# Earlier turn of the small vectors (and the SiLU of the conditioning vectors), through another PSUM bank

A Trainium2 kernel in raw Bass, reviewed for correctness before it was run.

## The reference

~~~python
import math
import jax, jax.numpy as jnp
from jax import lax
import numpy as np
D_MODEL = 2048
BATCH = 1
SEQ = 256
DEPTH = 1
N_BRANCHES = 3
POOL_WINDOWS = (2, 4, 8, 16)
N_POOL_GROUPS = 4
POOL_DIM = D_MODEL // 2
POOL_GROUP_DIM = POOL_DIM // N_POOL_GROUPS
CONV_DIM = D_MODEL // 2
CONV_WIDTH = 3
N_HEADS = 8
HEAD_DIM = 128
N_KV_HEADS = 2
GROUP = N_HEADS // N_KV_HEADS
ATTN_DIM = N_HEADS * HEAD_DIM
IDX_HEADS = 16
IDX_DIM = 64
TOPK_MAX = 256
Q_BLOCK = 128
NUM_BUCKETS = 32
MAX_EXACT = NUM_BUCKETS // 2
MAX_DISTANCE = 128
BRANCH_DIM = D_MODEL // 2
MLP_HIDDEN = 4 * D_MODEL
NORM_EPS = 1e-6
IN_SPLITS = (POOL_DIM, CONV_DIM, CONV_DIM, CONV_DIM, ATTN_DIM, N_KV_HEADS * HEAD_DIM,
             N_KV_HEADS * HEAD_DIM, IDX_HEADS * IDX_DIM, IDX_DIM, IDX_HEADS)
IN_WIDTH = sum(IN_SPLITS)
def _split_points():
    pts, acc = [], 0
    for w in IN_SPLITS[:-1]:
        acc += w
        pts.append(acc)
    return pts
def rmsnorm(x, g):
    xf = x.astype(jnp.float32)
    y = xf * lax.rsqrt(jnp.mean(jnp.square(xf), axis=-1, keepdims=True) + NORM_EPS)
    return (y * g.astype(jnp.float32)).astype(x.dtype)
def t5_bucket(dist):
    n = jnp.maximum(dist, 0)
    nf = jnp.maximum(n, 1).astype(jnp.float32)
    large = MAX_EXACT + (jnp.log(nf / MAX_EXACT) / math.log(MAX_DISTANCE / MAX_EXACT)
                         * (NUM_BUCKETS - MAX_EXACT)).astype(jnp.int32)
    large = jnp.minimum(large, NUM_BUCKETS - 1)
    return jnp.where(n < MAX_EXACT, n, large)
def pool_mixer(u, pool_w, pool_scale):
    B, S, _ = u.shape
    ug = u.astype(jnp.float32).reshape(B, S, N_POOL_GROUPS, POOL_GROUP_DIM)
    c0 = jnp.concatenate([jnp.zeros((B, 1, N_POOL_GROUPS, POOL_GROUP_DIM), jnp.float32),
                          jnp.cumsum(ug, axis=1)], axis=1)
    t = jnp.arange(S)
    win = jnp.array(POOL_WINDOWS, jnp.int32)
    lo = jnp.maximum(t[:, None] + 1 - win[None, :], 0)
    g_ar = jnp.arange(N_POOL_GROUPS)[None, :]
    window_sum = c0[:, 1:] - c0[:, lo, g_ar]
    cnt = (t[:, None] + 1 - lo).astype(jnp.float32)[None, :, :, None]
    d = window_sum / cnt - ug
    y = jnp.einsum('bsgc,gcd->bsgd', d, pool_w.astype(jnp.float32))
    return (y.reshape(B, S, POOL_DIM) * pool_scale.astype(jnp.float32)).astype(u.dtype)
def conv_mixer(u, gate_c, gate_b, conv_w):
    z = gate_c * u
    y = lax.conv_general_dilated(z, conv_w[:, None, :], window_strides=(1,),
                                 padding=[(CONV_WIDTH - 1, 0)],
                                 dimension_numbers=('NWC', 'WIO', 'NWC'),
                                 feature_group_count=CONV_DIM)
    return gate_b * y
def sparse_attention(q, k, v, q_idx, k_idx, w_idx, rel_bias):
    B, S = q.shape[0], q.shape[1]
    topk = min(TOPK_MAX, S // 4)
    nblk = S // Q_BLOCK
    key_pos = jnp.arange(S)
    k_idx32 = k_idx.astype(jnp.float32)
    table = rel_bias.astype(jnp.float32)
    def to_blocks(a):
        return jnp.moveaxis(a.reshape((B, nblk, Q_BLOCK) + a.shape[2:]), 1, 0)
    def block_fn(args):
        qb, qib, wb, blk = args
        q_pos = blk * Q_BLOCK + jnp.arange(Q_BLOCK)
        dots = jnp.einsum('bthd,bsd->bths', qib.astype(jnp.float32), k_idx32)
        score = jnp.einsum('bth,bths->bts', wb.astype(jnp.float32) * IDX_HEADS ** -0.5,
                           jax.nn.relu(dots))
        causal = key_pos[None, :] <= q_pos[:, None]
        score = jnp.where(causal[None], score, -jnp.inf)
        _, idx = lax.top_k(score, topk)
        k_sel = jax.vmap(lambda kb, ib: kb[ib])(k, idx)
        v_sel = jax.vmap(lambda vb, ib: vb[ib])(v, idx)
        qg = qb.reshape(B, Q_BLOCK, N_KV_HEADS, GROUP, HEAD_DIM).astype(jnp.float32)
        logits = jnp.einsum('btgrd,btkgd->btgrk', qg, k_sel.astype(jnp.float32)) * HEAD_DIM ** -0.5
        dist = q_pos[None, :, None] - idx
        bias = table[t5_bucket(dist)]
        bias = bias.reshape(B, Q_BLOCK, topk, N_KV_HEADS, GROUP).transpose(0, 1, 3, 4, 2)
        logits = jnp.where((dist >= 0)[:, :, None, None, :], logits + bias, -jnp.inf)
        p = jax.nn.softmax(logits, axis=-1)
        o = jnp.einsum('btgrk,btkgd->btgrd', p, v_sel.astype(jnp.float32))
        return o.reshape(B, Q_BLOCK, ATTN_DIM).astype(q.dtype)
    out = lax.map(block_fn, (to_blocks(q), to_blocks(q_idx), to_blocks(w_idx),
                             jnp.arange(nblk, dtype=jnp.int32)))
    return jnp.moveaxis(out, 0, 1).reshape(B, S, ATTN_DIM)
def first_inputs(seed: int = 0) -> dict:
    key = jax.random.key(seed)
    ks = jax.random.split(key, 13)
    def nrm(k, shape, scale):
        return jax.random.normal(k, shape, jnp.float32) * scale
    return {
        'x': nrm(ks[0], (BATCH, SEQ, D_MODEL), 1.0),
        'norm_gains': 1.0 + nrm(ks[1], (DEPTH, 4, D_MODEL), 0.05),
        'w_in': nrm(ks[2], (DEPTH, D_MODEL, IN_WIDTH), D_MODEL ** -0.5),
        'pool_w': nrm(ks[3], (DEPTH, N_POOL_GROUPS, POOL_GROUP_DIM, POOL_GROUP_DIM), POOL_GROUP_DIM ** -0.5),
        'pool_scale': 1.0 + nrm(ks[4], (DEPTH, POOL_DIM), 0.05),
        'conv_w': nrm(ks[5], (DEPTH, CONV_WIDTH, CONV_DIM), CONV_WIDTH ** -0.5),
        'rel_bias': nrm(ks[6], (NUM_BUCKETS, N_HEADS), 0.5),
        'w_branch': nrm(ks[7], (DEPTH, N_BRANCHES, BRANCH_DIM, D_MODEL), BRANCH_DIM ** -0.5),
        'w_gate': nrm(ks[8], (DEPTH, D_MODEL, N_BRANCHES * D_MODEL), D_MODEL ** -0.5),
        'b_gate': nrm(ks[9], (DEPTH, N_BRANCHES, D_MODEL), 0.1),
        'w_out': nrm(ks[10], (DEPTH, D_MODEL, D_MODEL), D_MODEL ** -0.5),
        'w_up': nrm(ks[11], (DEPTH, D_MODEL, MLP_HIDDEN), D_MODEL ** -0.5),
        'w_down': nrm(ks[12], (DEPTH, MLP_HIDDEN, D_MODEL), MLP_HIDDEN ** -0.5),
    }
def first_block(x, norm_gains, w_in, pool_w, pool_scale, conv_w, rel_bias, w_branch,
              w_gate, b_gate, w_out, w_up, w_down):
    B, S, D = x.shape
    pts = _split_points()
    for l in range(DEPTH):
        g = norm_gains[l]
        h = rmsnorm(x, g[0])
        proj = h @ w_in[l]
        (u_pool, u_conv, c_gate, b_gate_conv, q, k, v, qi, ki, wi) = jnp.split(proj, pts, axis=-1)
        y_pool = pool_mixer(u_pool, pool_w[l], pool_scale[l])
        y_conv = conv_mixer(u_conv, c_gate, b_gate_conv, conv_w[l])
        y_attn = sparse_attention(q.reshape(B, S, N_HEADS, HEAD_DIM),
                                  k.reshape(B, S, N_KV_HEADS, HEAD_DIM),
                                  v.reshape(B, S, N_KV_HEADS, HEAD_DIM),
                                  qi.reshape(B, S, IDX_HEADS, IDX_DIM), ki, wi, rel_bias)
        branches = jnp.stack([y_pool, y_conv, y_attn], axis=2)
        up = jnp.einsum('bsnc,ncd->bsnd', branches, w_branch[l])
        gates = jax.nn.sigmoid((h @ w_gate[l]).reshape(B, S, N_BRANCHES, D) + b_gate[l])
        mixed = jnp.sum(gates * up, axis=2) @ w_out[l]
        x = x + rmsnorm(mixed, g[1])
        h = rmsnorm(x, g[2])
        m = jnp.square(jax.nn.relu(h @ w_up[l])) @ w_down[l]
        x = x + rmsnorm(m, g[3])
    return x
CTX_LEN = 256
GRID_W = 64
ATT_W = (3 * D_MODEL) // 4
N_Q_HEADS = ATT_W // HEAD_DIM
N_KV_HEADS_2 = 4
Q_PER_KV = N_Q_HEADS // N_KV_HEADS_2
KV_W = N_KV_HEADS_2 * HEAD_DIM
FNET_W = D_MODEL // 4
N_FNET_GROUPS = 4
FNET_GROUP = FNET_W // N_FNET_GROUPS
ROPE_THETA = 10000.0
ROPE_AXIS_DIM = HEAD_DIM // 2
ROPE_NFREQ = ROPE_AXIS_DIM // 2
EPS = 1e-6
OFF_Q = 0
OFF_K = OFF_Q + ATT_W
OFF_V = OFF_K + KV_W
OFF_ZA = OFF_V + KV_W
OFF_UB = OFF_ZA + ATT_W
OFF_ZB = OFF_UB + FNET_W
OFF_GA = OFF_ZB + FNET_W
OFF_GB = OFF_GA + D_MODEL
IN_W = OFF_GB + D_MODEL
R_ZA = 0
R_UB = OFF_UB - OFF_ZA
R_ZB = OFF_ZB - OFF_ZA
R_GA = OFF_GA - OFF_ZA
R_GB = OFF_GB - OFF_ZA
def _rmsnorm(x, g):
    xf = x.astype(jnp.float32)
    y = xf * lax.rsqrt(jnp.mean(xf * xf, axis=-1, keepdims=True) + EPS)
    return (y * g.astype(jnp.float32)).astype(x.dtype)
def _modulate(h, shift, scale):
    return h * (1 + scale) + shift
def _heads(p, lo, n_heads):
    b, n, _ = p.shape
    return p[..., lo:lo + n_heads * HEAD_DIM].reshape(b, n, n_heads, HEAD_DIM)
def _axial_rope_tables(n_tokens):
    rows = n_tokens // GRID_W
    row_pos = jnp.repeat(jnp.arange(rows, dtype=jnp.float32), GRID_W)
    col_pos = jnp.tile(jnp.arange(GRID_W, dtype=jnp.float32), rows)
    inv = ROPE_THETA ** (-jnp.arange(ROPE_NFREQ, dtype=jnp.float32) / ROPE_NFREQ)
    ang = jnp.stack([row_pos[:, None] * inv, col_pos[:, None] * inv], axis=1)
    return jnp.cos(ang), jnp.sin(ang)
def _rope(x, cos, sin):
    b, n, h, _ = x.shape
    xf = x.astype(jnp.float32).reshape(b, n, h, 2, 2, ROPE_NFREQ)
    x1, x2 = xf[..., 0, :], xf[..., 1, :]
    cc, ss = cos[None, :, None], sin[None, :, None]
    out = jnp.stack([x1 * cc - x2 * ss, x2 * cc + x1 * ss], axis=-2)
    return out.reshape(b, n, h, HEAD_DIM).astype(x.dtype)
def _attention(q, k, v):
    b, n = q.shape[:2]
    nblk = n // Q_BLOCK
    qb = q.reshape(b, nblk, Q_BLOCK, N_KV_HEADS_2, Q_PER_KV, HEAD_DIM).transpose(1, 0, 2, 3, 4, 5)
    def block(qi):
        s = jnp.einsum('bqhgd,bkhd->bhgqk', qi, k, preferred_element_type=jnp.float32)
        w = jax.nn.softmax(s, axis=-1).astype(v.dtype)
        return jnp.einsum('bhgqk,bkhd->bqhgd', w, v)
    o = lax.map(block, qb)
    return o.transpose(1, 0, 2, 3, 4, 5).reshape(b, n, ATT_W)
def _fourier_mix(u):
    b, n, _ = u.shape
    ug = u.astype(jnp.float32).reshape(b, n, N_FNET_GROUPS, FNET_GROUP)
    y = jnp.fft.fftn(ug, axes=(1, 3), norm="ortho").real
    return y.reshape(b, n, FNET_W).astype(u.dtype)
def _merge(p_rest, attn, w_pa, w_pb, w_o):
    z_a = p_rest[..., R_ZA:R_UB]
    u_b = p_rest[..., R_UB:R_ZB]
    z_b = p_rest[..., R_ZB:R_GA]
    g_a = jax.nn.sigmoid(p_rest[..., R_GA:R_GB])
    g_b = jax.nn.sigmoid(p_rest[..., R_GB:])
    y_a = (attn * jax.nn.silu(z_a)) @ w_pa
    y_b = (_fourier_mix(u_b) * jax.nn.silu(z_b)) @ w_pb
    return (g_a * y_a + g_b * y_b) @ w_o
def second_inputs(seed: int = 0) -> dict:
    key = jax.random.key(seed)
    ks = jax.random.split(key, 16)
    f32 = jnp.float32
    nrm = lambda k, shape, s: jax.random.normal(k, shape, f32) * s
    return {
        "x": nrm(ks[0], (BATCH, SEQ, D_MODEL), 1.0),
        "c": nrm(ks[1], (BATCH, D_MODEL), 1.0),
        "ctx": nrm(ks[2], (BATCH, CTX_LEN, D_MODEL), 1.0),
        "c_ctx": nrm(ks[3], (D_MODEL,), 1.0),
        "w_ada": nrm(ks[4], (DEPTH, D_MODEL, 3 * D_MODEL), D_MODEL ** -0.5),
        "b_ada": nrm(ks[5], (DEPTH, 3 * D_MODEL), 0.01),
        "norm_g": 1.0 + nrm(ks[6], (DEPTH, D_MODEL), 0.01),
        "w_in": nrm(ks[7], (DEPTH, D_MODEL, IN_W), D_MODEL ** -0.5),
        "q_norm_g": 1.0 + nrm(ks[8], (DEPTH, HEAD_DIM), 0.01),
        "k_norm_g": 1.0 + nrm(ks[9], (DEPTH, HEAD_DIM), 0.01),
        "w_proj_a": nrm(ks[10], (DEPTH, ATT_W, D_MODEL), ATT_W ** -0.5),
        "w_proj_b": nrm(ks[11], (DEPTH, FNET_W, D_MODEL), FNET_W ** -0.5),
        "w_out": nrm(ks[12], (DEPTH, D_MODEL, D_MODEL), D_MODEL ** -0.5),
        "final_g": 1.0 + nrm(ks[13], (D_MODEL,), 0.01),
    }
def second_block(x, c, ctx, c_ctx, w_ada, b_ada, norm_g, w_in, q_norm_g, k_norm_g,
              w_proj_a, w_proj_b, w_out, final_g):
    n_lat = x.shape[1]
    cos, sin = _axial_rope_tables(n_lat)
    q_scale = HEAD_DIM ** -0.5
    silu_c = jax.nn.silu(c)
    silu_cc = jax.nn.silu(c_ctx)
    xs, cs = x, ctx
    for l in range(DEPTH):
        last = l == DEPTH - 1
        w_l = w_in[l]
        shift, scale, gate = jnp.split(silu_c @ w_ada[l] + b_ada[l], 3, axis=-1)
        shift_c, scale_c, gate_c = jnp.split(silu_cc @ w_ada[l] + b_ada[l], 3, axis=-1)
        h = _modulate(_rmsnorm(xs, norm_g[l]), shift[:, None], scale[:, None])
        hc = _modulate(_rmsnorm(cs, norm_g[l]), shift_c, scale_c)
        pc_kv = hc @ w_l[:, OFF_K:OFF_ZA]
        kc = _rmsnorm(_heads(pc_kv, 0, N_KV_HEADS_2), k_norm_g[l])
        vc = _heads(pc_kv, KV_W, N_KV_HEADS_2)
        p = h @ w_l
        q = _rope(_rmsnorm(_heads(p, OFF_Q, N_Q_HEADS), q_norm_g[l]), cos, sin) * q_scale
        k = _rope(_rmsnorm(_heads(p, OFF_K, N_KV_HEADS_2), k_norm_g[l]), cos, sin)
        v = _heads(p, OFF_V, N_KV_HEADS_2)
        attn = _attention(q, jnp.concatenate([k, kc], axis=1), jnp.concatenate([v, vc], axis=1))
        y = _merge(p[..., OFF_ZA:], attn, w_proj_a[l], w_proj_b[l], w_out[l])
        new_xs = xs + gate[:, None] * y
        if not last:
            qc = _rmsnorm(_heads(hc @ w_l[:, OFF_Q:OFF_K], 0, N_Q_HEADS), q_norm_g[l]) * q_scale
            attn_c = _attention(qc, kc, vc)
            yc = _merge(hc @ w_l[:, OFF_ZA:], attn_c, w_proj_a[l], w_proj_b[l], w_out[l])
            cs = cs + gate_c * yc
        xs = new_xs
    return _rmsnorm(xs, final_g)
def setup_inputs(seed=0):
    out = dict(first_inputs(seed))
    for name, value in second_inputs(seed + 1).items():
        if name != "x":
            out[name + "_2"] = value
    return out
def reference(
    x, norm_gains, w_in, pool_w, pool_scale, conv_w, rel_bias, w_branch, w_gate, b_gate, w_out,
    w_up, w_down, c_2, ctx_2, c_ctx_2, w_ada_2, b_ada_2, norm_g_2, w_in_2, q_norm_g_2,
    k_norm_g_2, w_proj_a_2, w_proj_b_2, w_out_2, final_g_2,
):
    x = first_block(
        x, norm_gains, w_in, pool_w, pool_scale, conv_w, rel_bias, w_branch, w_gate, b_gate,
        w_out, w_up, w_down,
    )
    return second_block(
        x, c_2, ctx_2, c_ctx_2, w_ada_2, b_ada_2, norm_g_2, w_in_2, q_norm_g_2, k_norm_g_2,
        w_proj_a_2, w_proj_b_2, w_out_2, final_g_2,
    )
_drawn_inputs = setup_inputs
def setup_inputs(seed=0):
    import zlib
    import numpy as np
    out = dict(_drawn_inputs(seed))
    spreads = {}
    factors = {'ctx_2': 5.758,
     'b_ada_2': 8.0,
     'norm_g_2': 8.0,
     'q_norm_g_2': 8.0,
     'k_norm_g_2': 8.0,
     'final_g_2': 5.563}
    for name, (base, spread) in spreads.items():
        noise = np.random.default_rng([zlib.crc32(name.encode()), seed]).standard_normal(out[name].shape)
        drawn = base * np.exp(spread * noise) if base else spread * noise
        out[name] = __import__('jax').numpy.asarray(drawn.astype(out[name].dtype))
    for name, factor in factors.items():
        out[name] = (out[name] * factor).astype(out[name].dtype)
    return out
~~~

## The kernel before

This version read memory that it had not written, or went out of bounds:

~~~text
RuntimeError: Attempt to read data for sbuf tensor csil_83 (id: 40) accessed memory that's uninitialized
~~~

Parts that the change does not touch are left out, as marked.

~~~python
import math
from collections import defaultdict
from contextlib import ExitStack
import numpy as np
import concourse.bass as bass
from concourse import mybir
from concourse.alu_op_type import AluOpType as ALU
ACT = mybir.ActivationFunctionType
AX = mybir.AxisListType.X
F32 = mybir.dt.float32
F32R = mybir.dt.float32r
D = 2048
EPS = 1e-6
KC = 2
NRAW = 5
NSPL = 4
AHEAD = 3
WARM = 12
ATT_SCALE = 128 ** -0.5
BIG = 1e30
SKEW = 128 * 513 + 384
def constants():
# ... lines 23 to 34 left out
    rc = np.tile(np.stack([co, co], 2).reshape(256, 128), (1, 4))
    rs = np.tile(np.stack([-si, si], 2).reshape(256, 128), (1, 4))
# ... lines 37 to 43 left out
    f = {"k_ident": np.eye(128), "k_recip": np.tile(1.0 / np.arange(1, 17), (128, 1)), "k_onehot": onehot, "k_cm": cm, "k_rc": rc, "k_rs": rs,
         "k_cs": cs, "k_cd": cd}
    return {n: np.ascontiguousarray(v, dtype=np.float32) for n, v in f.items()}
RELEASES = {"copy": 2, "kk": 2, "vw": 2, "pool": 2, "cu": 2, "cc": 2, "cb": 2, "gate": 4, "br": 2, "wo": 2, "up": 2, "dn": 2,
# ... lines 48 to 60 left out
def job_list(a):
# ... lines 62 to 65 left out
    jobs = [Job("qi0", "W", "x0", w_in, blk(5632), "copy", fresh=True),
            Job("qi1", "W", "x0", w_in, blk(6144), "copy"),
            Job("kk", "W", "x0", w_in, [(5120, 256), (6656, 64), (6656, 64)], "kk"),
            Job("vw", "T", "x0", w_in, [(5376, 256), (6720, 16)], "vw"),
# ... lines 70 to 105 left out
def program(nc, a, out, scratch_e, scratch_x):
    ctx = ExitStack()
    with ctx:
        ctx.enter_context(nc.allow_low_precision("float32 values are kept in two exact float32r parts"))
        jobs = job_list(a)
        chunks, of, given = [], {}, [0, 0]
        for i, j in enumerate(jobs):
            of[j.name] = j
            j.pair, j.first = i % 2, len(chunks)
            chunks += [(j, k) for k in range(0, j.nkt, KC)]
            j.end = len(chunks)
            j.before = given[j.pair]
            given[j.pair] += RELEASES[j.ep]
            j.after = given[j.pair]
        NQ = len(chunks)
        ends = {j.end - 1: j for j in jobs}
        ada_after = defaultdict(list)
        n = 0
        for q in (list(range(of["qi1"].first + 2, of["vw"].first, 3)) + list(range(of["pool0"].first, NQ, 3)))[:13] + list(range(of["q0"].first + 2, NQ, 3))[:51]:
            ada_after[q].append(n)
            n += 1
        for q in list(range(of["ga1"].first + 3, NQ, 2))[:32]:
            ada_after[q].append(n)
            n += 1
        loads = []
        ada_at = {}
        for q in range(NQ):
            loads.append(("w", q))
            for i in ada_after[q]:
                ada_at[i] = q
                loads.append(("ada", i))
        pe_at, act_at, dve_at = defaultdict(list), defaultdict(list), defaultdict(list)
        def side(table, q, part, *arg):
            table[q].append((part, arg))
        side(pe_at, 7, "vectors_b")
        side(dve_at, 8, "vectors_b", 0)
        side(act_at, 8, "vectors_b")
        side(dve_at, 9, "vectors_b", 1)
        for u in range(2, 8):
            side(pe_at, u - 1, "turn_x", u)
        for u in range(3, 8):
            side(act_at, u - 2, "turn_x", u)
            side(dve_at, u - 2, "turn_x", u)
        side(pe_at, 8, "bias_row")
        side(dve_at, 9, "bias_row")
        units = [(1, par, i) for par in range(2) for i in range(4)] + [(0, par, i) for par in range(2) for i in range(2)]
        for u in range(12):
            q = of["vw"].end + 1 + 4 * (u // 2)
            side(pe_at, q, "index_dots", u)
            side(act_at, q + 1, "index_relu", u)
            side(dve_at, q + 1 + 2 * (u % 2), "index_sum", u)
        for tt in range(2):
            for r in range(4):
                side(dve_at, of["vw"].end + 25 + 4 * tt + r, "top_rounds", tt, r)
        for g in range(4):
            q = of["vw"].end + 11 + 4 * g
            side(dve_at, q, "pool_window", g)
            side(pe_at, q + 2, "pool_weight", g)
            side(act_at, q + 3, "pool_scale", g)
            side(dve_at, q + 3, "pool_low", g)
        for b in range(2):
            for c in range(4):
                side(dve_at, of[f"cc{b}"].end + 1 + c, "conv_taps", b, c)
        for i in range(4):
            q = of["q1"].end + 2 + 10 * i
            for h in (2 * i, 2 * i + 1):
                side(pe_at, q, "scores1", h)
                side(dve_at, q + 1, "softmax1_max", h)
                side(act_at, q + 1, "softmax1_exp", h)
                side(dve_at, q + 2, "softmax1_scale", h)
                side(pe_at, q + 5, "turn1", h)
                side(act_at, q + 6, "turn1", h)
                side(pe_at, q + 8, "values1", h)
                side(act_at, q + 9, "values1", h)
                side(dve_at, q + 9, "values1", h)
        side(dve_at, 20, "fold_map")
        for j in range(8):
            for f in range(2):
                side(dve_at, ada_at[8 * j + 7] - 2 + f, "ada_quarters", j, f)
        side(pe_at, ada_at[63] + 2, "ada_fold")
        side(dve_at, ada_at[63] + 3, "ada_columns")
        for tt in range(2):
            q = of["wo0"].first + 3 + 2 * tt
            side(act_at, q, "ctx_square", tt)
            side(dve_at, q, "row_var", 1, tt)
            side(dve_at, q + 1, "row_norm", 1, tt)
            side(dve_at, of["wo3"].end + tt, "x1_add", tt)
            q = of["wo3"].end + 1 + tt
            side(act_at, q, "x1_square", tt)
            side(dve_at, q, "row_var", 2, tt)
            side(dve_at, q + 1, "row_norm", 2, tt)
            q = of["dn33"].end + 1 + tt
            side(dve_at, q, "mlp_add", tt)
            q = of["dn33"].end + 2 + tt
            side(act_at, q, "x2_square", tt)
            side(dve_at, q, "row_var", 3, tt)
            side(dve_at, q + 1, "row_norm", 3, tt)
        for s, q0, n in ((1, of["wo0"].first + 9, 1), (2, of["kc"].first + 6, 2), (3, of["vc"].first + 7, 2)):
            for i in range(8):
                side(pe_at, q0 + i // 4 * (4 // n), "turn_x", 8 * s + i)
                side(act_at, q0 + i // n, "turn_x", 8 * s + i)
                side(dve_at, q0 + i // n, "turn_x", 8 * s + i)
        for s, name in enumerate(("kc", "k", "qq0", "qq1", "qq2")):
            q = of[name].end
            for tt in range(2):
                side(act_at, q + tt, "scale_qk", s, tt)
                if s:
                    side(dve_at, q + tt, "rotate", s, tt)
                side(pe_at, q + (7 if s == 3 else 5), "turn_qk", s, tt)
                side(act_at, q + (7 if s == 3 else 5), "turn_qk", s, tt)
        heads2 = [of["za0"].first + 6, of["qq1"].first + 5, of["za1"].end, of["zb"].first + 1, of["ga0"].first + 3, of["ga0"].first + 10]
        for i in range(6):
            q = heads2[i]
            for h in (2 * i, 2 * i + 1):
                side(pe_at, q, "scores2", h)
                side(dve_at, q + 1, "softmax2_max", h)
                side(act_at, q + 1, "softmax2_exp", h)
                side(dve_at, q + 1, "softmax2_scale", h)
                side(pe_at, q + 3, "turn2", h)
                side(act_at, q + 4, "turn2", h)
                side(pe_at, q + 6, "values2", h)
                side(dve_at, q + 7, "values2", h)
                side(act_at, q + 7, "values2", h)
        for g in range(4):
            q = of["zb"].end + 2 + 3 * g
            side(pe_at, q, "fourier_t", g)
            side(act_at, q + 1, "fourier_t", g)
            side(pe_at, q + 3, "fourier_d", g)
            side(dve_at, q + 4, "fourier_d", g)
            side(act_at, q + 4, "fourier_d", g)
        top = [(nc.sbuf_base + 63) // 64 * 64]
        def at(name, shape, off, dt=F32):
# ... lines 238 to 260 left out
        tmp = [sb(f"tmp{i}", [128, 512]) for i in range(6)]
        ident = sb("ident", [128, 128])
        vat = sb("vat", [128, 112])
        vbt = sb("vbt", [128, 114])
        csil = sb("csil", [128, 32])
        abt = sb("abt", [128, 32, 2])
# ... lines 267 to 301 left out
        foldm = bg("foldm", [128, 128], 71.5)
        vsu = bg("vsu", [128, 128], 44)
        erow = bg("erow", [128, 384], 22)
        ktc = bg("ktc", [128, 4, 256], 0)
        vc = bg("vc", [128, 2, 512], 4)
        X = bg("X", [128, 2, 2048], 8)
# ... lines 308 to 340 left out
        bank = [ctx.enter_context(nc.psum_tensor(f"ps{i}", [128, 512], F32)) for i in range(8)]
# ... lines 342 to 345 left out
        def sem(name):
            return ctx.enter_context(nc.semaphore("s_" + name))
# ... lines 348 to 355 left out
        s_x = [sem(f"x_rows{i}") for i in range(4)]
        s_va, s_vb, s_ident = sem("vectors_a"), sem("vectors_b"), sem("ident")
        s_vst, s_vat, s_vsu, s_vbt, s_csig, s_csil = sem("va_turned"), sem("vat"), sem("vb_turned"), sem("vbt"), sem("c_sigmoid"), sem("c_silu")
        s_cm, s_gqk, s_oneh, s_relb, s_pm, s_pw = sem("cm"), sem("gqk"), sem("oneh"), sem("rel_bias"), sem("recip"), sem("pw")
# ... lines 360 to 393 left out
        QK = ("kc", "k", "qq0", "qq1", "qq2")
        SILU = ("za0", "za1", "zb", "za2")
        ROWS = ("x0", "ctx", "x1", "x2")
# ... lines 397 to 402 left out
        def _(sp):
            def rows_of(x, tt):
                return a[x][0, 128 * tt:128 * tt + 128, :]
            for i in range(4):
                t, c = i // 2, 1024 * (i % 2)
                sp.dma_start(x0[:, t, c:c + 1024], rows_of("x", t)[:, c:c + 1024]).then_inc(s_x[i], 16)
            sp.dma_start(ident[:, :], a["k_ident"]).then_inc(s_ident, 16)
            sp.dma_start(vst[0:64, :], a["norm_gains"].rearrange("l g (r c) -> (l g r) c", c=128)).then_inc(s_va, 16)
            sp.dma_start(vst[64:112, :], a["b_gate"].rearrange("l g (r c) -> (l g r) c", c=128)).then_inc(s_va, 16)
            for i, (kind, m) in enumerate(loads):
                if i == 4:
                    r0 = 0
                    for name, n, pat in (("pool_scale", 8, "l (r c) -> (l r) c"), ("conv_w", 24, "l k (r c) -> (l k r) c"),
                                         ("norm_g_2", 16, "l (r c) -> (l r) c"), ("q_norm_g_2", 1, None), ("k_norm_g_2", 1, None),
                                         ("c_2", 16, "l (r c) -> (l r) c"), ("c_ctx_2", 16, "(r c) -> r c")):
                        sp.dma_start(vsu[r0:r0 + n, :], a[name] if pat is None else a[name].rearrange(pat, c=128)).then_inc(s_vb, 16)
                        r0 += n
                    sp.dma_start(vsu[82:114, :], a["b_ada_2"][:, 0:4096].rearrange("l (r c) -> (l r) c", c=128)).then_inc(s_vb, 16)
                if i >= NRAW:
                    was, mm = loads[i - NRAW]
# ... lines 423 to 545 left out
        def _(pe):
            def turn_x0(u):
# ... lines 548 to 550 left out
                    pe.wait_ge(s_x0a, 1)
                else:
                    pe.wait_ge(s_x0n, (2, 3, 0, 0, 4, 4, 4, 4)[u])
                if u >= 2:
                    pe.wait_ge(s_oper, u - 1)
                for kt in (2 * u, 2 * u + 1):
                    for tt in range(2):
                        mm = pe.transpose(bank[4 + kt % 4][:, 128 * tt:128 * tt + 128], x0[:, tt, 128 * kt:128 * kt + 128], ident[:, :])
                    mm.then_inc(s_turn0, 1)
            def turn_x(u):
                s, kp = u // 8, u % 8
                if s == 0:
                    turn_x0(u)
                    return
                src = (None, ctxs, macc, macc)[s]
                ps = bank[4 + u % 4]
                if kp == 0:
                    pe.wait_ge(s_rows, 2 * s)
                if kp >= 4:
                    pe.wait_ge(s_turned, u - 11)
                elif kp == 0 and s == 1:
                    pe.wait_ge(s_ya, 8)
                    pe.wait_ge(s_acol, 1)
                elif s == 2:
                    pe.wait_ge(s_turned, u - 11)
                elif kp == 0 and s == 3:
                    pe.wait_ge(s_qkr, 2)
                for i in range(4):
                    kt, tt = 2 * kp + i // 2, i % 2
                    mm = pe.transpose(ps[:, 128 * i:128 * i + 128], src[:, tt, 128 * kt:128 * kt + 128], ident[:, :])
                mm.then_inc(s_turn, 1)
            def vectors_b():
                pe.wait_ge(s_vb, 128)
                pe.wait_ge(s_oper, 8)
                pe.transpose(bank[7][:, 128:242], vsu[0:114, :], ident[0:114, 0:114]).then_inc(s_vsu, 1)
            def bias_row():
                pe.wait_ge(s_oneh, 16)
                pe.wait_ge(s_relb, 16)
                pe.matmul(bank[4][0:8, 0:384], a5[0:32, 0:8], oneh[0:32, :], start=True, stop=True).then_inc(s_erow, 1)
            def ada_fold():
                pe.wait_ge(s_adaq, 16)
                pe.matmul(bank[6][:, 0:256], foldm[:, :], quart[:, :, :, :], start=True, stop=True).then_inc(s_adaf, 1)
            def index_dots(u):
                tt, par, i = units[u]
                nh, nk = (2, 256) if tt else (4, 128)
                lo, ps = 64 * par, bank[4 + u % 2]
                if u == 0:
                    pe.wait_ge(s_pair[of["qi0"].pair], of["qi0"].after)
                    pe.wait_ge(s_pair[of["qi1"].pair], of["qi1"].after)
                    pe.wait_ge(s_pair[of["kk"].pair], of["kk"].after)
                    pe.wait_ge(s_erow_v, 1)
                if u >= 2:
                    pe.wait_ge(s_idxr, u - 1)
                for j in range(nh):
                    h = par + 2 * (nh * i + j)
                    mm = pe.matmul(ps[:, j * nk:(j + 1) * nk], qb[lo:lo + 64, h // 2, 128 * tt:128 * tt + 128], kid[lo:lo + 64, 0:nk],
                                   start=True, stop=True)
                mm.then_inc(s_idx, 1)
            def pool_weight(g):
                if g == 0:
                    pe.wait_ge(s_pw, 16)
                pe.wait_ge(s_winr, g + 1)
                if g:
                    pe.wait_ge(s_psc, 2 * g)
                for dt in range(2):
                    for ct in range(2):
                        mm = pe.matmul(bank[7][:, 256 * dt:256 * dt + 256], pw[:, g, ct, 128 * dt:128 * dt + 128],
                                       tmp[4][:, 256 * ct:256 * ct + 256], start=ct == 0, stop=ct == 1)
                mm.then_inc(s_pwm, 1)
            def scores1(h):
                ps = bank[4 + h % 2]
                if h == 0:
# ... lines 623 to 629 left out
            def turn1(h):
                ps, p = bank[4 + h % 2], tmp[2 + 2 * (h % 2)]
                pe.wait_ge(s_p1, h + 1)
                for i in range(3):
                    mm = pe.transpose(ps[:, 128 * i:128 * i + 128], p[:, 128 * i:128 * i + 128], ident[:, :])
                mm.then_inc(s_tr1, 1)
            def values1(h):
# ... lines 637 to 642 left out
            def turn_qk(s, tt):
                ps, t1 = (bank[6 + tt], tmp[4 + tt]) if s == 0 else (bank[4 + tt], rot[tt])
                pe.wait_ge(s_rot, 2 * s + tt + 1)
                if s == 0:
                    pe.wait_ge(s_turned, 15 + tt)
                elif s == 1:
                    pe.wait_ge(s_turned, 21 + tt)
                elif s == 2:
                    pe.wait_ge(s_qkr, 3 + tt)
                elif s == 3:
                    pe.wait_ge(s_att, 3)
                    pe.wait_ge(s_trr2, 8)
                elif s == 4:
                    pe.wait_ge(s_att, 7)
                    pe.wait_ge(s_trr2, 16)
                for h in range(4):
                    mm = pe.transpose(ps[:, 128 * h:128 * h + 128], t1[:, 128 * h:128 * h + 128], ident[:, :])
                mm.then_inc(s_qkt, 1)
            def scores2(h):
# ... lines 662 to 664 left out
                if h == 0:
                    pe.wait_ge(s_pair[of["vx"].pair], of["vx"].after)
                    pe.wait_ge(s_turned, 24)
                elif h == 8:
                    pe.wait_ge(s_four, 4)
                if h >= 2:
# ... lines 671 to 677 left out
            def turn2(h):
                e = h % 2
                for tt in range(2):
                    ps, p = bank[4 + 2 * e + tt], tmp[2 * e + tt]
                    pe.wait_ge(s_p2, 2 * h + tt + 1)
                    for i in range(4):
                        mm = pe.transpose(ps[:, 128 * i:128 * i + 128], p[:, 128 * i:128 * i + 128], ident[:, :])
                    mm.then_inc(s_tr2, 1)
            def values2(h):
# ... lines 687 to 707 left out
            def fourier_d(g):
                pe.wait_ge(s_ftr, g + 1)
                if g:
                    pe.wait_ge(s_four, g)
                for i in range(2):
                    mm = pe.matmul(bank[7][:, 0:256], cdt[:, i, :], tmp[4][:, 256 * i:256 * i + 256], start=i == 0, stop=i == 1)
                mm.then_inc(s_fd, 1)
            parts = {"turn_x": turn_x, "vectors_b": vectors_b, "bias_row": bias_row, "ada_fold": ada_fold, "index_dots": index_dots, "pool_weight": pool_weight,
                     "scores1": scores1, "turn1": turn1, "values1": values1, "turn_x": turn_x,
                     "turn_qk": turn_qk, "scores2": scores2, "turn2": turn2, "values2": values2, "fourier_t": fourier_t, "fourier_d": fourier_d}
            def operand_wait(job, k):
                if job.x in ("x0", "ctx", "x1", "x2"):
                    pe.wait_ge(s_oper, 8 * ("x0", "ctx", "x1", "x2").index(job.x) + k // 2 + 1)
                elif job.x == "pool":
                    pe.wait_ge(s_plo, k // 2 + 1)
                elif job.x == "conv":
                    pe.wait_ge(s_clo, k // 2 + 1)
                elif job.x == "ya":
                    pe.wait_ge(s_ya, k + 2)
                elif job.x == "mix":
                    pe.wait_ge(s_mix, k // 2 + 1)
                elif job.x == "att":
                    pe.wait_ge(s_att, k + 2)
                elif job.x == "four":
                    pe.wait_ge(s_four, k + 2)
                elif job.x == "mg":
                    pe.wait_ge(s_mg, k // 2 + 1)
                else:
                    pe.wait_ge(s_hid, 8 * job.arg[0] + k // 2 + 1)
            def chunk(q, tts=(0, 1)):
                job, k = chunks[q]
                banks = pair_of(job)
                xh, xl = hi_of[job.x], lo_of[job.x]
                h, l = whi[job.mode][q % NSPL], wlo[job.mode][q % NSPL]
                if k == 0 and job.before:
                    pe.wait_ge(s_pair[job.pair], job.before)
                if job.fresh and q:
                    operand_wait(job, k)
                if q:
                    pe.wait_ge(s_lo, q + 1)
                for kk in range(KC):
                    if q == 0:
                        pe.wait_ge((s_lo0, s_lo)[kk], 1)
                        pe.wait_ge((s_oper0, s_oper)[kk], 1)
                    ka, first, last = job.kt0 + k + kk, k + kk == 0, k + kk == job.nkt - 1
                    if job.mode == "T":
                        for tt in tts:
                            o = banks[tt][:, 0:job.n]
                            th, tl = xh[:, ka, 128 * tt:128 * tt + 128], xl[:, ka, 128 * tt:128 * tt + 128]
                            pe.matmul(o, th, h[:, kk, 0:job.n], start=first, stop=False, skip_group_check=True)
                            pe.matmul(o, th, l[:, kk, 0:job.n], start=False, stop=False, skip_group_check=True)
                            mm = pe.matmul(o, tl, h[:, kk, 0:job.n], start=False, stop=last, skip_group_check=True)
                    else:
                        for m in range(job.n // 128):
                            o = banks[m // 2][:, 256 * (m % 2):256 * (m % 2) + 256]
                            wh, wl = h[:, kk, 128 * m:128 * m + 128], l[:, kk, 128 * m:128 * m + 128]
                            pe.matmul(o, wh, xh[:, ka, :], start=first and m % 2 == 0, stop=False, skip_group_check=True)
                            pe.matmul(o, wh, xl[:, ka, :], start=False, stop=False, skip_group_check=True)
                            mm = pe.matmul(o, wl, xh[:, ka, :], start=False, stop=last, skip_group_check=True)
                if 1 in tts:
                    mm.then_inc(s_pe, 1)
                elif q == NQ - 1:
                    mm.then_inc(s_o2first, 1)
            pe.wait_ge(s_zero, 1)
            for i in range(WARM):
                pe.matmul(bank[3][:, 0:256], tmp[0][:, 0:128], tmp[0][:, 0:256], start=True, stop=True)
            pe.wait_ge(s_ident, 16)
            pe.wait_ge(s_va, 32)
            pe.transpose(bank[7][:, 0:112], vst[0:112, :], ident[0:112, 0:112]).then_inc(s_vst, 1)
            turn_x(0)
            turn_x(1)
            assert not any(pe_at[q] for q in range(NQ - NSPL, NQ))
            for q in range(NQ - NSPL):
                for name, arg in pe_at[q]:
                    parts[name](*arg)
                chunk(q)
# ... lines 784 to 787 left out
        def _(act):
# ... lines 789 to 812 left out
            def turn_x(u):
# ... lines 814 to 819 left out
                if kp >= 2:
                    act.wait_ge(s_oper, u - 1)
                if u == 8:
                    act.wait_ge(s_acol, 1)
                elif u == 24:
                    act.wait_ge(s_dnsq, 8)
                for j in range(2):
# ... lines 827 to 830 left out
                i.then_inc(s_turned, 1)
            def vectors_b():
                act.wait_ge(s_vbt, 1)
                act.activation(csil[:, :], vbt[:, 50:82], ACT.Sigmoid).then_inc(s_csig, 1)
            def index_relu(u):
                act.wait_ge(s_idx, u + 1)
# ... lines 837 to 839 left out
            def pool_scale(g):
# ... lines 841 to 843 left out
                for dt in range(2):
                    c = 2 * g + dt
                    act.activation(tmp[5][:, 256 * dt:256 * dt + 256], bank[7][:, 256 * dt:256 * dt + 256], ACT.Copy,
                                   scale=vbt[:, c:c + 1]).then_inc(s_psc, 1)
                act.wait_ge(s_psc, 2 * g + 2)
                act.activation(op1h[:, 2 * g:2 * g + 2, :], half(tmp[5]), ACT.Copy).then_inc(s_phi, 1)
            def softmax1_exp(h):
                p, st = tmp[2 + 2 * (h % 2)], col(f"a1_{h}", 8)
                act.wait_ge(s_max1, h + 1)
                for tt in range(2):
                    L = p[:, 0:128] if tt == 0 else p[:, 128:384]
# ... lines 855 to 876 left out
            def softmax2_exp(h):
                e = h % 2
                for tt in range(2):
                    st = col(f"a2_{h}{tt}", 4)
                    act.wait_ge(s_max2, 2 * h + tt + 1)
                    if h >= 2 and tt == 0:
                        act.wait_ge(s_av2, h - 1)
                    act.activation(tmp[2 * e + tt][:, :], bank[4 + 2 * e + tt][:, :], ACT.Exp, bias=st[:, 1:2], scale=ATT_SCALE,
# ... lines 885 to 900 left out
            def fourier_d(g):
                act.wait_ge(s_fv, g + 1)
                act.activation(op1h[:, 12 + g, :], tmp[5][:, 0:256], ACT.Copy).then_inc(s_fhi, 1)
            parts = {"vectors_b": vectors_b, "ctx_square": ctx_square, "x1_square": x1_square, "x2_square": x2_square, "turn_x": turn_x, "index_relu": index_relu,
                     "pool_scale": pool_scale, "softmax1_exp": softmax1_exp,
                     "turn1": turn1, "values1": values1, "scale_qk": scale_qk, "turn_qk": turn_qk, "softmax2_exp": softmax2_exp, "turn2": turn2,
                     "values2": values2, "fourier_t": fourier_t, "fourier_d": fourier_d}
            def ep_copy(job, b0, b1):
                c = {"qi0": 0, "qi1": 4, "q0": 0, "q1": 4}[job.name]
                if job.name == "q0":
                    act.wait_ge(s_idx, 12)
# ... lines 912 to 931 left out
            def ep_gate(job, b0, b1):
                n, c = job.arg
                g = gt[c % 2]
                if n == 0 and c < 2:
                    act.wait_ge(s_cy, 8)
                else:
                    was = of["b%d%d" % divmod(4 * n + c - 2, 4)]
                    if n == 0 or (n == 1 and c < 2):
                        act.wait_ge(s_pair[was.pair], was.after)
                    else:
# ... lines 942 to 961 left out
            def ep_up(job, b0, b1):
                blk, c = job.arg
                for i, b in ((0, b0), (1, b1)):
                    u = 8 * blk + 2 * c + i
                    if u >= 4:
                        act.wait_ge(s_hid, u - 3)
                    elif u >= 2:
                        act.wait_ge(s_qkt, u - 1)
                    elif u == 0:
                        act.wait_ge(s_oper, 24)
                    act.activation(tmp[2 + u % 4][:, :], b[:, :], ACT.Relu).then_inc(s_pair[job.pair], 1)
                for i in range(2):
                    u, k = 8 * blk + 2 * c + i, 4 * c + 2 * i
                    if u == 0:
                        act.wait_ge(s_pe, of["wo3"].end)
                    elif c == 0 and i == 0:
                        act.wait_ge(s_pe, of[f"dn{blk - 1}3"].end)
                    act.wait_ge(s_hsq, u + 1)
                    act.activation(op1h[:, k:k + 2, :], half(tmp[2 + u % 4]), ACT.Copy).then_inc(s_hhi, 1)
            def ep_dn(job, b0, b1):
                blk, c = job.arg
                for tt, b in ((0, b0), (1, b1)):
                    m = macc[:, tt, 512 * c:512 * c + 512]
                    if blk == 0:
                        if c == 0 and tt == 0:
                            act.wait_ge(s_turn, 24)
                        act.activation(m, b[:, :], ACT.Copy).then_inc(s_pair[job.pair], 1)
                    elif blk == 3:
                        act.wait_ge(s_pair[job.pair], job.before + tt + 1)
                        if c >= 2:
                            act.wait_ge(s_dnsq, 2 * c + tt - 3)
                        elif c == 0 and tt == 0:
                            act.wait_ge(s_hid, 32)
                        act.activation(tmp[2 + (2 * c + tt) % 4][:, :], m, ACT.Square, accum_out=ss_all[:, 1, tt, c:c + 1]).then_inc(s_dnsq, 1)
# ... lines 996 to 1051 left out
            for i in range(4):
                t, c = i // 2, 1024 * (i % 2)
                act.wait_ge(s_x[i], 16)
                if i == 2:
                    act.wait_ge(s_x0sq, 1)
                elif i == 3:
                    act.wait_ge(s_sumsq, 1)
                dst = norm_col("x0", t)[0] if i % 2 else col("x0_parts")[:, t:t + 1]
# ... lines 1060 to 1069 left out
            for q in range(NQ):
                for name, arg in act_at[q]:
                    parts[name](*arg)
                if q + AHEAD < NQ:
                    high(q + AHEAD)
                if q in ends and ends[q].ep in eps:
                    if q < NQ - 1:
                        act.wait_ge(s_pe, q + 1)
                    eps[ends[q].ep](ends[q], *pair_of(ends[q]))
        @block.vector
        def _(v):
# ... lines 1081 to 1090 left out
            def ada(i):
# ... lines 1092 to 1094 left out
                b, n = landed["ada", i]
                if k0 == 0 and j == 8:
                    v.wait_ge(s_av2, 12)
                elif k0 == 0 and j == 9:
                    v.wait_ge(s_av2, 12)
                elif k0 == 0 and j >= 10:
                    v.wait_ge(s_adav, j - 9)
                v.wait_ge(s_raw[b], n)
                for kk in range(KC):
                    for f in range(vecs):
# ... lines 1105 to 1108 left out
                        else:
                            if kk == 0 and f == vecs - 1:
                                v.wait_ge(s_ada, i)
                            else:
                                v.wait_ge(own.sem, summed[f])
                            op = v.scalar_tensor_tensor(o, w, c, o, ALU.mult, ALU.add)
                        if kk == KC - 1 and f == vecs - 1:
                            op.then_inc(s_ada, 1)
                        else:
# ... lines 1118 to 1120 left out
                ss, rs = norm_col(name, tt)
                v.tensor_scalar(rs, ss, 1.0 / n, EPS, ALU.mult, ALU.add).then_inc(s_var, 1)
            def row_var(s, tt):
                v.wait_ge(s_sumsq, 2 * s + tt + 1)
                variance(ROWS[s], tt, D)
            def row_norm(s, tt):
                src, dst = ((x0, x0), (ctxs, ctxs), (X, macc), (X, macc))[s]
                v.wait_ge(s_rstd, norm_no[ROWS[s], tt])
                v.tensor_scalar(dst[:, tt, :], src[:, tt, :], norm_col(ROWS[s], tt)[1], None, ALU.mult).then_inc(s_rows, 1)
            def low_x0(u, j):
                k = 2 * u + j
                v.wait_ge(s_x0hi, k + 1)
                i = v.scalar_tensor_tensor(op0l[:, k, :], bank[4 + k % 4][:, 0:256], vat[:, k:k + 1], op0h[:, k, :].bitcast(F32), ALU.mult, ALU.subtract)
                if j:
                    i.then_inc(s_oper, 1)
                elif u == 0:
                    i.then_inc(s_oper0, 1)
            def turn_x(u):
                if u < 8:
                    low_x0(u, 0)
                    low_x0(u, 1)
                    return
                s, k = u // 8, 2 * (u % 8)
                h, l, x = (op0h, hch)[s == 1][:, k:k + 2, :], (op0l, hcl)[s == 1][:, k:k + 2, :], half(tmp[2 + u % 2])
                if u == 8:
                    v.wait_ge(s_pe, of["b23"].end)
                v.wait_ge(s_turned, u - 7)
                v.tensor_copy(h, x).then_inc(own.sem, own.up())
                v.wait_ge(own.sem, own.n)
                v.tensor_tensor(l, x, h.bitcast(F32), ALU.subtract).then_inc(s_oper, 1)
            def vectors_b(step):
                if step == 0:
                    v.wait_ge(s_vsu, 1)
                    v.tensor_copy(vbt[:, :], bank[7][:, 128:242]).then_inc(s_vbt, 1)
                else:
                    v.wait_ge(s_csig, 1)
                    v.tensor_tensor(csil[:, :], csil[:, :], vbt[:, 50:82], ALU.mult).then_inc(s_csil, 1)
                    v.wait_ge(s_csil, 1)
            def bias_row():
                v.wait_ge(s_erow, 1)
                v.tensor_copy(erow[0:8, :], bank[4][0:8, 0:384]).then_inc(s_erow_v, 1)
            def index_sum(u):
                tt, par, i = units[u]
                nh, nk = (2, 256) if tt else (4, 128)
                s, first = sc[:, tt, 0:nk], u in (0, 8)
                if u == 0:
                    v.wait_ge(s_erow_w, 16)
                    v.wait_ge(s_pair[of["vw"].pair], of["vw"].after)
                v.wait_ge(s_idxr, u + 1)
                for j in range(nh):
                    h = par + 2 * (nh * i + j)
                    r, w = tmp[2 + u % 2][:, j * nk:(j + 1) * nk], wi[:, tt, h:h + 1]
                    if j:
                        v.wait_ge(own.sem, own.n)
                    elif not first:
                        v.wait_ge(s_idxs, u)
                    if first and j == 0:
                        op = v.tensor_scalar(s, r, w, None, ALU.mult)
                    else:
                        op = v.scalar_tensor_tensor(s, r, w, s, ALU.mult, ALU.add)
                    if j == nh - 1:
                        op.then_inc(s_idxs, 1)
                    else:
                        op.then_inc(own.sem, own.up())
            def top_rounds(tt, r):
                nk = 128 * (tt + 1)
                s, w, m, c = sc[:, tt, 0:nk], wk[:, tt, 0:nk], mk[:, tt, 0:nk], cm[:, tt, 0:nk]
# ... lines 1188 to 1228 left out
            def conv_taps(b, c):
# ... lines 1230 to 1232 left out
                for k in range(3):
                    w = vbt[:, 8 + 8 * k + ct:8 + 8 * k + ct + 1]
                    if k == 0:
                        v.tensor_scalar(cu[:, c, :], cz[:, c, 0:256], w, None, ALU.mult).then_inc(own.sem, own.up())
# ... lines 1237 to 1272 left out
            def fold_map():
                v.wait_ge(s_ident, 16)
                v.tensor_reduce(quad[:, :], ident[:, :].rearrange("p (g i) -> p g i", g=4), AX, ALU.add).then_inc(own.sem, own.up())
                v.tensor_reduce(quart[:, 0, :, :].rearrange("p f b -> p (f b)"), ident[:, :].rearrange("p (g i) -> p i g", g=4), AX, ALU.add).then_inc(own.sem, own.up())
                v.wait_ge(own.sem, own.n)
                v.tensor_copy(foldm[:, :].rearrange("p (g i) -> p g i", g=4),
# ... lines 1279 to 1287 left out
            def ada_columns():
# ... lines 1289 to 1296 left out
                for f in range(2):
                    v.tensor_tensor(abt[:, :, f], abt[:, :, f], vbt[:, 82:114], ALU.add).then_inc(own.sem, own.up())
                v.wait_ge(own.sem, own.n)
                for f in range(2):
                    op = v.scalar_tensor_tensor(acol[:, :, f], abt[:, 16:32, f], 1.0, vbt[:, 32:48], ALU.add, ALU.mult)
                op.then_inc(s_acol, 1)
            def x1_add(tt):
# ... lines 1304 to 1311 left out
            def rotate(s, tt):
                t1, t2 = rot[tt], rot[2 + tt]
                sv, dv, rv = (x.rearrange("p (a h f) -> p a h f", h=2, f=32) for x in (t1[:, :], t2[:, :], rst[:, tt, :]))
                if s == 1 and tt == 0:
                    v.wait_ge(s_rope, 32)
                v.wait_ge(s_qks, 2 * s + tt - 1)
# ... lines 1318 to 1583 left out
_INS = ["x", "norm_gains", "w_in", "pool_w", "pool_scale", "conv_w", "rel_bias", "w_branch", "w_gate", "b_gate",
        "w_out", "w_up", "w_down", "c_2", "ctx_2", "c_ctx_2", "w_ada_2", "b_ada_2", "norm_g_2", "w_in_2",
        "q_norm_g_2", "k_norm_g_2", "w_proj_a_2", "w_proj_b_2", "w_out_2", "final_g_2"]
def kernel(**inputs):
# ... lines 1588 to 1593 left out
    for name, v in given.items():
        arrays[f"in_{name}"] = v
        aps[name] = nc.dram_tensor(f"in_{name}", v.shape, mybir.dt.from_np(v.dtype), kind="ExternalInput").ap()
    out = nc.dram_tensor("out_dram", (1, 256, D), F32, kind="ExternalOutput").ap()
    se = nc.dram_tensor("scratch_e", (8, SKEW + 384), F32).ap()
    sx = nc.dram_tensor("scratch_x", (256, D), F32).ap()
# ... lines 1600 to 1603 left out
~~~

## The change

The adaLN products on VectorE now start early in the weight stream and read `csil`, so the packed small vectors must be transposed, copied to `vbt` and put through SiLU before the first of them. The whole `vectors_b` chain moves two chunks earlier. It transposes into `bank[3]`, which is idle until job `qi1`, so it need not wait for the x0 turns to leave `bank[7]`. `qi1` waits for the copy before its first matmul, and `bias_row` moves one chunk earlier and takes over the `s_oper` wait for `bank[4]`.

~~~diff
--- before.py
+++ after.py
@@ -136,19 +136,19 @@
                 loads.append(("ada", i))
         pe_at, act_at, dve_at = defaultdict(list), defaultdict(list), defaultdict(list)
         def side(table, q, part, *arg):
             table[q].append((part, arg))
-        side(pe_at, 7, "vectors_b")
-        side(dve_at, 8, "vectors_b", 0)
-        side(act_at, 8, "vectors_b")
-        side(dve_at, 9, "vectors_b", 1)
+        side(pe_at, 5, "vectors_b")
+        side(dve_at, 6, "vectors_b", 0)
+        side(act_at, 6, "vectors_b")
+        side(dve_at, 7, "vectors_b", 1)
         for u in range(2, 8):
             side(pe_at, u - 1, "turn_x", u)
         for u in range(3, 8):
             side(act_at, u - 2, "turn_x", u)
             side(dve_at, u - 2, "turn_x", u)
-        side(pe_at, 8, "bias_row")
-        side(dve_at, 9, "bias_row")
+        side(pe_at, 7, "bias_row")
+        side(dve_at, 8, "bias_row")
         units = [(1, par, i) for par in range(2) for i in range(4)] + [(0, par, i) for par in range(2) for i in range(2)]
         for u in range(12):
             q = of["vw"].end + 1 + 4 * (u // 2)
             side(pe_at, q, "index_dots", u)
@@ -580,13 +580,13 @@
                     mm = pe.transpose(ps[:, 128 * i:128 * i + 128], src[:, tt, 128 * kt:128 * kt + 128], ident[:, :])
                 mm.then_inc(s_turn, 1)
             def vectors_b():
                 pe.wait_ge(s_vb, 128)
-                pe.wait_ge(s_oper, 8)
-                pe.transpose(bank[7][:, 128:242], vsu[0:114, :], ident[0:114, 0:114]).then_inc(s_vsu, 1)
+                pe.transpose(bank[3][:, 128:242], vsu[0:114, :], ident[0:114, 0:114]).then_inc(s_vsu, 1)
             def bias_row():
                 pe.wait_ge(s_oneh, 16)
                 pe.wait_ge(s_relb, 16)
+                pe.wait_ge(s_oper, 8)
                 pe.matmul(bank[4][0:8, 0:384], a5[0:32, 0:8], oneh[0:32, :], start=True, stop=True).then_inc(s_erow, 1)
             def ada_fold():
                 pe.wait_ge(s_adaq, 16)
                 pe.matmul(bank[6][:, 0:256], foldm[:, :], quart[:, :, :, :], start=True, stop=True).then_inc(s_adaf, 1)
@@ -740,8 +740,10 @@
                 xh, xl = hi_of[job.x], lo_of[job.x]
                 h, l = whi[job.mode][q % NSPL], wlo[job.mode][q % NSPL]
                 if k == 0 and job.before:
                     pe.wait_ge(s_pair[job.pair], job.before)
+                elif job.name == "qi1" and k == 0:
+                    pe.wait_ge(s_vbt, 1)
                 if job.fresh and q:
                     operand_wait(job, k)
                 if q:
                     pe.wait_ge(s_lo, q + 1)
@@ -1150,9 +1152,9 @@
                 v.tensor_tensor(l, x, h.bitcast(F32), ALU.subtract).then_inc(s_oper, 1)
             def vectors_b(step):
                 if step == 0:
                     v.wait_ge(s_vsu, 1)
-                    v.tensor_copy(vbt[:, :], bank[7][:, 128:242]).then_inc(s_vbt, 1)
+                    v.tensor_copy(vbt[:, :], bank[3][:, 128:242]).then_inc(s_vbt, 1)
                 else:
                     v.wait_ge(s_csig, 1)
                     v.tensor_tensor(csil[:, :], csil[:, :], vbt[:, 50:82], ALU.mult).then_inc(s_csil, 1)
                     v.wait_ge(s_csil, 1)
~~~

## The check

The check is the build for the chip, then a run in the instruction-level simulator with its race detector on. The run must end, and the outputs must be finite and agree with the reference within bounds. The ways it can end:

A. it passes
B. a data race: two accesses to the same memory (SBUF, PSUM or DRAM) that nothing orders, a PSUM bank conflict among them
C. a semaphore race: a wait that different increments can meet, or an increment or clear that is not ordered with a wait and can change what the wait sees
D. deadlock or hang: instructions wait on each other for ever, whether the build finds the cycle, the simulator stops, or the run times out
E. NaN or inf turns up in an output or on the way
F. wrong values: finite, but they differ from the reference by more than the check allows
G. a read of memory that was never written or still holds another tile's data, or an access out of bounds
H. the build refuses the kernel: no space, an operand or instruction that the hardware rules do not allow, or a check of the builder such as low-precision accumulation
I. the chip stops the program with an error

## The review, before the run

**Is `csil` written before its first reader?** `qi0` and `qi1` have eight chunks each, so `of["qi1"].first + 2` is 10 and `ada(0)` belongs to chunk 10. With `AHEAD = 3`, VectorE should reach it in step 7, after `low(10)`. That agrees with `ada_quarters` being placed at `ada_at[8 * j + 7] - 2`. The old SiLU ran at step 9, hence the old error.

Step 1 of `vectors_b` is now in `dve_at[7]`. The shown ACT loop runs its side parts before `high(q + AHEAD)`. If the hidden VectorE loop has the same shape, SiLU precedes `ada(0)` within step 7, with `v.wait_ge(s_csil, 1)` between them. The margin is zero steps, and the loop body is not visible. This place deserves the least trust.

**bank[3].** Earlier writers are the WARM matmuls, on the same engine and never read. The transpose writes columns 128:242 at PE step 5. VectorE copies after `v.wait_ge(s_vsu, 1)`. The next writer is `qi1` at chunk 8. There `job.before` is 0, because `qi1` is the first job of pair 1, so the `elif` is reached and `pe.wait_ge(s_vbt, 1)` runs. Chunks 5 to 7 write banks 0 and 1, and the x0 turns write banks 4 to 7, so no PE write meets the read. In `qi1`, m=2 starts with `start=True`. By the Trainium skill's page "PSUM — Partial Sum Buffer" this clears the written-bits of the whole bank, so the transpose's leftovers do not get added in.

**bank[4] and bank[7].** `vectors_b` no longer touches bank 7, so dropping its `s_oper` wait is sound. `bias_row` writes bank 4 and now has `pe.wait_ge(s_oper, 8)` itself. `index_dots` still waits for `s_erow_v`.

**Deadlock.**
- In PE step 5, `vectors_b` waits only for `s_vb` at 128. Seven listed loads plus `b_ada_2` make eight DMAs of 16. They are issued at load index 4, before the first ring wait at index 5.
- VectorE step 5 needs `turn_x(7)` from PE step 6. PE step 6 needs `s_oper` 6, which is `low_x0(5)` at VectorE step 3.
- VectorE step 6 needs PE step 5, ACT step 6 needs VectorE step 6, and VectorE step 7 needs ACT step 6.
- PE step 7 needs `s_oper` 8, from VectorE step 5. PE step 8 needs `s_vbt`, from VectorE step 6. No cycle appears.
- The raw ring: `ada(0)` is load 11 and reuses the slot of load 6, consumed at step 3.
- `bias_row` also waits for `s_oneh` and `s_relb` one chunk earlier. Their DMAs are in hidden lines. Only a dependence on chunk 7 would close a cycle.

**Other buffers.** `vsu` rows sum to 8+24+16+1+1+16+16+32 = 114, all loaded, matching `vbt` and the 114 bank columns. `csil` reads `vbt[:, 50:82]`, which is `c_2` and `c_ctx_2`. `erow` is written one step earlier, but only after `s_erow`. PE sends that after `s_oper` 8, so any x0 bytes beneath it have been turned. The `tmp[0]` reads by WARM precede `s_vsu`, so VectorE work after step 6 is ordered behind them.

**Semaphores.** `s_vsu`, `s_vbt`, `s_csig` and `s_csil` each have one shown increment. `s_oper` is raised only by VectorE, in order.

**Numerics.** The same values move through another bank, with no change of dtype or arithmetic.

**What remains.** The earlier run stopped at its `csil` read, so code behind that point may hide an older fault, in particular the aliased `bg` buffers and the ada accumulators.

Chances: A 0.75, B 0.06, C 0.01, D 0.05, E 0.01, F 0.05, G 0.05, H 0.02, I 0.00.

Forecast: A

## The result

The version deadlocked.

~~~text
DeadlockException: Deadlock detected!
simulate(): machine quiescent with 50 timeline(s) still parked — deadlock:
  core 0 I-1007: parked on SemWait { wait: SyncWait { sync_type: semaphore, id: 106, ant_name: Some("s_chunk_low"), wait_mode: sem_ge_imm, wait_value: Some(340), wait_reg: None }, receive_overhead_ns: 0 }
  core 0 I-10210: parked on DeviceAcquire { device: Engine { engine: PE, component: WAIT_STAGE }, role: OTHER, parts: DeviceParts { mask: 65535, mode: 0 } }
  core 0 I-10210: parked on SemWait { wait: SyncWait { sync_type: semaphore, id: 106, ant_name: Some("s_chunk_low"), wait_mode: sem_ge_imm, wait_value: Some(340), wait_reg: None }, receive_overhead_ns: 29 }
  core 0 I-10211: parked on DeviceAcquire { device: Engine { engine: PE, component: WAIT_STAGE }, role: OTHER, parts: DeviceParts { mask: 65535, mode: 0 } }
  core 0 I-10212: parked on DeviceAcquire { device: Engine { engine: PE, component: WAIT_STAGE }, role: OTHER, parts: DeviceParts { mask: 65535, mode: 0 } }
  core 0 I-10213: parked on DeviceAcquire { device: Engine { engine: PE, component: WAIT_STAGE }, role: OTHER, parts: DeviceParts { mask: 65535, mode: 0 } }
  core 0 I-10214: parked on DeviceAcquire { device: Engine { engine: PE, component: WAIT_STAGE }, role: OTHER, parts: DeviceParts { mask: 65535, mode: 0 } }
  core 0 I-10215: parked on DeviceAcquire { device: Engine { engine: PE, component: WAIT_STAGE }, role: OTHER, parts: DeviceParts { mask: 65535, mode: 0 } }
  core 0 I-10216: parked on DeviceAcquire { device: Engine { engine: PE, component: WAIT_STAGE }, role: OTHER, parts: DeviceParts { mask: 65535, mode: 0 } }
  core 0 I-10217: parked on DeviceAcquire { device: Engine { engine: PE, component: WAIT_STAGE }, role: OTHER, parts: DeviceParts { mask: 65535, mode: 0 } }
  core 0 I-10226: parked on DeviceAcquire { device: Engine { engine: PE, component: WAIT_STAGE }, role: OTHER, parts: De
~~~

## The repair

A later version passed the same check. Against the failing version:

~~~diff
--- before.py
+++ after.py
@@ -980,19 +980,19 @@
                         act.wait_ge(s_pe, of[f"dn{blk - 1}3"].end)
                     act.wait_ge(s_hsq, u + 1)
                     act.activation(op1h[:, k:k + 2, :], half(tmp[2 + u % 4]), ACT.Copy).then_inc(s_hhi, 1)
             def ep_dn(job, b0, b1):
                 blk, c = job.arg
                 for tt, b in ((0, b0), (1, b1)):
                     m = macc[:, tt, 512 * c:512 * c + 512]
                     if blk == 0:
                         if c == 0 and tt == 0:
-                            act.wait_ge(s_turn, 24)
+                            act.wait_ge(s_turn, 16)
                         act.activation(m, b[:, :], ACT.Copy).then_inc(s_pair[job.pair], 1)
                     elif blk == 3:
                         act.wait_ge(s_pair[job.pair], job.before + tt + 1)
                         if c >= 2:
                             act.wait_ge(s_dnsq, 2 * c + tt - 3)
                         elif c == 0 and tt == 0:
                             act.wait_ge(s_hid, 32)
                         act.activation(tmp[2 + (2 * c + tt) % 4][:, :], m, ACT.Square, accum_out=ss_all[:, 1, tt, c:c + 1]).then_inc(s_dnsq, 1)
             def ep_qk(job, b0, b1):
~~~

## Why

The fault is one line in `ep_dn`, on ScalarE, in the epilogue of job `dn00`: `act.wait_ge(s_turn, 24)`. The change did not touch it. It was already in the earlier version, whose run ended sooner, at the unwritten `csil`.

**What the wait is for.** `ep_dn` with `blk == 0` overwrites `macc`. Before that, `macc` holds the normalised x1 rows, which the PE turns as set `s = 2`, from `src = (None, ctxs, macc, macc)[s]`. The epilogue must therefore wait until those turns have read `macc`.

**How far `s_turn` can count.** In the PE's `turn_x`, units u = 0..7 go to `turn_x0` and return. They raise another semaphore, through `mm.then_inc(s_turn0, 1)`. Only u = 8..31 reach `mm.then_inc(s_turn, 1)`.
- ctx (u = 8..15) brings `s_turn` to 8.
- x1 (u = 16..23) brings it to 16.
- x2 (u = 24..31) brings it to 24.

So 24 means that x2 has been turned. It would mean x1 only if the eight x0 units were counted too.

**The cycle, in code order.** On ScalarE the wait stands at the end of `dn00`. On the PE, turns 24..31 are placed from `of["vc"].first + 7`. The first of them runs `pe.wait_ge(s_rows, 2 * s)`, that is 6, which needs `row_norm` of set 3. VectorE places that at `of["dn33"].end + 3` and later, because x2 exists only after the whole MLP.

ScalarE is thus waiting at the first `dn` job for turns that follow the last one. While it stands there it makes no further `high(q + AHEAD)`. The PE runs through the chunks already prepared and stops, before it reaches turn 24.

**The message.** Assuming that `s_chunk_low` is the name of `s_lo`, `pe.wait_ge(s_lo, q + 1)` at 340 is chunk 339. Its high part, with `AHEAD = 3`, is issued in ScalarE's step 336. ScalarE parked in the epilogue of step 335 has issued up to `high(338)` and no more, which fits.

The widths in the reference also give 336 chunks up to the end of `dn00`:
- 26 jobs of eight chunks: `qi0`, `qi1`, `kk`, `vw`, two pool, six conv, `q0`, `q1` and twelve first-block gate jobs;
- twelve branch jobs of four chunks;
- ten more jobs of eight: four `wo`, `kc`, four `up` and `dn00`.

That is 208 + 48 + 80 = 336, so `dn00` would end with chunk 335. This assumes that `kc` is the only second-block job before it; the job list is not printed in full.

**The repair.** The single changed line, `act.wait_ge(s_turn, 16)`, removes the deadlock. It is a real cure: 16 is exactly the last x1 turn, so `macc` is overwritten only after the x1 turns that read it have finished, and every such turn comes earlier in the schedule. The other lines in that hunk are context. The `vectors_b` move, the use of `bank[3]` and the `s_vbt` wait in `qi1` are not altered by the repair, and the repaired version passed with them.

**What is not settled.** The printed log is cut and shows no instruction parked on `s_turn`. It does not name the engine of I-1007. The step from high to low parts on VectorE is in lines left out. Passing after this one change is what decides the cause.

## On a chip

Yes, it would do harm: ScalarE would wait for a count that the PE can reach only after ScalarE goes on, so the kernel would hang there too. This rests on the code and on the Trainium skill's page "Debugging Trainium Hangs", which lists an unsatisfiable set of semaphore waits among the kernel-level causes; it was not run on a chip.

## The review in hindsight

The review judged the changed lines rightly: they stay in the version that passed. It went wrong in scope. Its deadlock section traced steps 3 to 8, the raw ring and the loads of `bias_row`, and found "No cycle appears", and its semaphore section counted only the four vector semaphores and `s_oper`. The rest of the program was not traced, although the earlier run had stopped at `csil` and so gave no evidence for anything behind it.

The review said as much under "What remains", but pointed at "the aliased `bg` buffers and the ada accumulators" and gave D 0.05.

The fault was in printed lines. `act.wait_ge(s_turn, 24)` stands in `ep_dn` under `blk == 0` and `c == 0`. `turn_x` shows that u below 8 returns through `turn_x0`, which raises `s_turn0`, so 24 is the end of set 3. `pe.wait_ge(s_rows, 2 * s)` and the `side` lines for `row_norm` and `turn_x` place set 3 after `dn33`. Asking which unit delivers the 24th increment would have shown the cycle before any run.

## What to carry to other kernels

When the previous run stopped early, everything behind that point is untested, so review it as new code even if the diff does not touch it. For each wait with a literal number, name the instruction that makes the increment of that number, and place it in the schedule against the waiter. Check also which trips raise the semaphore at all: a special path for the first set, such as `turn_x0`, may raise another one and shift every later count.
